# A change to a kernel

A Trainium2 kernel in Tile. Each change is traced through the code before it is run; then its result is given, and at the end why.

## The inputs

From the reference program:

~~~python
D_MODEL = 1024
BATCH = 1
SEQ = 1024
DEPTH = 2
DEC_BATCH = 8
DEC_SEQ = 8
PAST_LEN = 1024
PAGE_SIZE = 128
N_META = 16
N_EVEN = (DEPTH + 1) // 2
N_ODD = DEPTH // 2
D_SSM = D_MODEL // 2
SSM_GROUP = 16
N_SSM_GROUPS = D_SSM // SSM_GROUP
SSM_STATE = 64
HEAD_DIM = 64
N_Q_HEADS = (D_MODEL // 2) // HEAD_DIM
N_KV_HEADS = 2
GQ = N_Q_HEADS // N_KV_HEADS
D_Q = N_Q_HEADS * HEAD_DIM
D_KV = N_KV_HEADS * HEAD_DIM
D_IN_MIX = D_SSM + D_Q + 2 * D_KV
D_OUT_MIX = D_SSM + D_Q
WINDOW = 128
BLOCK = 128
N_BUCKETS = 32
MAX_DISTANCE = 128
CONV_DIM = D_MODEL
CONV_WIDTH = 31
D_FF = 2816
FFN_CONV_WIDTH = 3
EPS = 1e-6
NEG_INF = -1e30
kernel_name = 'hybrid_s5_swa_conformer_decode_step'
_first_inputs = setup_inputs
_narrow_inputs = setup_inputs
~~~

The reference program's inputs, by name, type and shape:

~~~text
x_prompt: float32 [1, 1024, 1024]
x_sample: float32 [8, 8, 1024]
state_ssm_re: float32 [1, 8, 32, 64]
state_ssm_im: float32 [1, 8, 32, 64]
cache_swa_k: float32 [1, 8, 128, 2, 64]
cache_swa_v: float32 [1, 8, 128, 2, 64]
state_conv: float32 [1, 8, 30, 1024]
state_ffn: float32 [2, 8, 2, 2816]
meta_tokens: float32 [16, 1024]
g_mix: float32 [2, 1024]
g_ffn: float32 [2, 1024]
g_final: float32 [1024]
w_in_mix: float32 [1, 1024, 1280]
ssm_lambda_re: float32 [1, 32, 64]
ssm_lambda_im: float32 [1, 32, 64]
ssm_log_step: float32 [1, 32]
ssm_b_re: float32 [1, 32, 64, 16]
ssm_b_im: float32 [1, 32, 64, 16]
ssm_c_re: float32 [1, 32, 16, 64]
ssm_c_im: float32 [1, 32, 16, 64]
ssm_d: float32 [1, 512]
ssm_w_glu: float32 [1, 512, 512]
ssm_b_glu: float32 [1, 512]
rel_bias: float32 [32, 8]
attn_sinks: float32 [1, 8]
w_out_mix: float32 [1, 1024, 1024]
conv_w_pw1: float32 [1, 1024, 2048]
conv_w_dw: float32 [1, 31, 1024]
conv_b_dw: float32 [1, 1024]
conv_ln_g: float32 [1, 1024]
conv_ln_b: float32 [1, 1024]
conv_w_pw2: float32 [1, 1024, 1024]
ffn_w_up: float32 [2, 1024, 5632]
ffn_w_conv: float32 [2, 3, 2816]
ffn_b_conv: float32 [2, 2816]
ffn_w_down: float32 [2, 2816, 1024]
~~~

## The kernel

This version passes the check below. Parts that the changes do not touch are left out, as marked.

~~~python
import math
from contextlib import ExitStack
import numpy as np
import concourse.bass as bass
import concourse.tile as tile
from concourse import mybir
from concourse._compat import with_exitstack
from concourse.masks import make_identity
F32 = mybir.dt.float32
F32R = mybir.dt.float32r
AF = mybir.ActivationFunctionType
OP = mybir.AluOpType
AX = mybir.AxisListType
PSUM = bass.MemoryType.PSUM
DRAM = bass.MemoryType.DRAM
P = 128
D = 1024
KT = D // P
DFF = 2816
NF = DFF // P
NMETA = 16
SEQ = 1024
DB = 8
DT = 8
HD = 64
WIN = 128
CW = 31
EPS = 1e-6
NEG = -1e30
INMIX = 1280
NK = 138
NKP = 130
# ... lines 33 to 38 stand in the diff
        self.n = n
        self.c = n // 2
        self.np = np_
        self.col0 = col0
        self.toks = [0, 128, 256, 384, n - 128]
class Weights:
    def __init__(self, nk, dma):
        self.nk = nk
        self.dma = dma
        n = -(-nk // 4)
        size = -(-nk // n)
        self.cuts = [(i * size, min(size, nk - i * size)) for i in range(n)]
        self.parts = {}
    def tiles(self, k):
        for i, (k0, n) in enumerate(self.cuts):
            if k0 <= k < k0 + n:
                hi, lo = self.parts[i]
                return hi[:, k - k0, :], lo[:, k - k0, :]
class Pair:
    def __init__(self, a, b):
        self.units = [a, b]
class Unit:
    def __init__(self, w, act, s, epi):
        self.w = w
        self.act = act
        self.s = s
        self.epi = epi
def dap(t, off, dims):
    return bass.AP(tensor=t.tensor, offset=t.offset + off, ap=dims)
class Trunk:
    def __init__(self, ctx, tc, a, o, stop=None, dbg=None):
        self.ctx, self.tc, self.nc = ctx, tc, tc.nc
        self.a, self.o = a, o
        self.A = Stream("A", 528, 528, 0)
        self.B = Stream("B", 576, 512, 528)
        self.bg = []
        self.dbg = dbg or {}
    def pools(self):
        tc, ctx = self.tc, self.ctx
        mk = lambda name, bufs=1, **k: ctx.enter_context(
            tc.tile_pool(name=name, bufs=bufs, reuse_waits="tile", **k))
        self.dram = ctx.enter_context(tc.tile_pool(name="dram", bufs=1, space=DRAM))
        self.psu = ctx.enter_context(tc.tile_pool(name="psu", bufs=3, space=PSUM))
        self.psb = ctx.enter_context(tc.tile_pool(name="psb", bufs=2, space=PSUM))
        self.const = mk("const")
        self.xa = mk("xa")
        self.xb = mk("xb")
        self.act = mk("act")
        self.wraw = mk("wraw", NRAW)
        self.wsp = mk("wsp", NSPL)
# ... lines 89 to 98 left out
        self.xbD = f("xbD", [P, KT * 576])
        self.xaD = f("xaD", [P, KT * 528])
        self.bD = f("bD", [8, P, 384])
    def right(self, name, bufs=1):
# ... lines 103 to 105 left out
    def small(self, shape, name="sm"):
        return self.tiny.tile(shape, F32, tag="s", name=name, padded_shape=[P, 16])
    def bank(self, name="bk"):
        return self.psb.tile([P, 512], F32, tag="b", name=name)
    def xtile(self, s, k):
        return (self.xA if s is self.A else self.xB)[:, k, :]
    def actpair(self, kind, k, n, rows=P):
        hi = self.act.tile([P, 576], F32R, tag=f"{kind}{k}h", name=f"{kind}{k}h")
        lo = self.act.tile([P, 576], F32R, tag=f"{kind}{k}l", name=f"{kind}{k}l")
        return hi[:, :n], lo[:, :n]
    def split(self, src, hi, lo, scale=None):
        nc = self.nc
        if scale is None:
            nc.scalar.copy(hi, src)
            nc.vector.tensor_tensor(lo, src, hi.bitcast(F32), op=OP.subtract)
        else:
            nc.scalar.activation(hi, src, AF.Copy, bias=0.0, scale=scale)
            nc.vector.scalar_tensor_tensor(lo, src, scale, hi.bitcast(F32), op0=OP.mult, op1=OP.subtract)
    def wblock(self, w2d, r0, nk, c0):
        def dma(raw, k0, n):
            r = r0 + k0 * P
            self.nc.sync.dma_start(raw[:, :n, :], w2d[r:r + n * P, c0:c0 + P].rearrange("(k p) m -> p k m", p=P))
        return Weights(nk, dma)
    def wblock_q(self, j):
        w = self.a["w_in_mix"][0]
        def dma(raw, k0, n):
            for h in range(2):
                c0 = 512 + h * 256 + j * HD
                self.nc.sync.dma_start(raw[:, :n, h * HD:(h + 1) * HD],
                                       w[k0 * P:(k0 + n) * P, c0:c0 + HD].rearrange("(k p) m -> p k m", p=P))
        return Weights(KT, dma)
    def wblock_oattn(self, m):
        w = self.a["w_out_mix"][0]
        def dma(raw, k0, n):
# ... lines 140 to 144 left out
    def plan(self, items):
# ... lines 146 to 148 left out
        for it in items:
            for u in (it.units if isinstance(it, Pair) else [it] if isinstance(it, Unit) else []):
                if u.w is not last:
                    last = u.w
                    u.w.p0 = len(self.pieces)
                    self.pieces += [(u.w, i) for i in range(len(u.w.cuts))]
    def load_to(self, n):
        while self.nl < min(n, len(self.pieces)):
            w, i = self.pieces[self.nl]
            raw = self.wraw.tile([P, 4, P], F32, tag="raw", name="raw")
            self.raws[self.nl] = raw
            w.dma(raw, *w.cuts[i])
            self.nl += 1
    def split_to(self, n):
        while True:
            self.load_to(self.ns + NRAW)
            if self.ns >= min(n, len(self.pieces)):
                break
            w, i = self.pieces[self.ns]
            k = w.cuts[i][1]
            hi = self.wsp.tile([P, 4, P], F32R, tag="whi", name="whi")
            lo = self.wsp.tile([P, 4, P], F32R, tag="wlo", name="wlo")
            w.parts[i] = (hi, lo)
            self.split(self.raws.pop(self.ns)[:, :k, :], hi[:, :k, :], lo[:, :k, :])
            self.ns += 1
    def run(self, items):
        for it in items:
            if not isinstance(it, (Unit, Pair)):
                it()
                continue
            units = it.units if isinstance(it, Pair) else [it]
            self.split_to(units[0].w.p0 + NSPL)
            for u, ps in zip(units, self.mm(units)):
                u.epi(ps)
    def mm(self, units):
        nc = self.nc
        acts, out = [], []
        for u in units:
            acts.append(u.act() if callable(u.act) else u.act)
            while len(acts[-1]) < u.w.nk:
                self.pump()
            out.append(self.psu.tile([P, 2, 512], F32, tag="u", name="pu"))
        nk = units[0].w.nk
        for k in range(nk):
            for u, act, ps in zip(units, acts, out):
                c = u.s.c
                hi, lo = act[k]
                whi, wlo = u.w.tiles(k)
                for pi, (wt, xt) in enumerate(((whi, hi), (whi, lo), (wlo, hi))):
# ... lines 198 to 209 stand in the diff
                    next(ent[0])
                except StopIteration:
                    self.bg.remove(ent)
                    break
    def add_bg(self, gen, rate=1.0):
        self.bg.append([gen, rate, 0.0])
    def drain_bg(self):
        while self.bg:
            self.pump()
    def rstd(self, ssq, out):
        nc = self.nc
        n = ssq.shape[-1]
        v = self.small([P, n], "v")
        nc.vector.tensor_scalar(v, ssq, 1.0 / D, EPS, op0=OP.mult, op1=OP.add)
        y = self.small([P, n], "y0")
        nc.gpsimd.tensor_tensor(y, v, self.mhalf[:, :n], op=OP.pow)
        t = self.small([P, n], "nt")
        nc.vector.tensor_tensor(t, y, y, op=OP.mult)
        nc.vector.tensor_tensor(t, t, v, op=OP.mult)
        nc.vector.tensor_scalar(t, t, -0.5, 1.5, op0=OP.mult, op1=OP.add)
        nc.vector.tensor_tensor(out, y, t, op=OP.mult)
    def tok_sums(self, s, acc):
        nc = self.nc
# ... lines 233 to 239 stand in the diff
        nc = self.nc
        ps = self.psu.tile([P, 2, 512], F32, tag="u", name="psum_r")
        flat = ps.rearrange("p a b -> p (a b)")
        for t, off in enumerate(s.toks):
            lo = 512 if t == 4 else off
            hi = min(off + P, s.n)
            nc.tensor.matmul(flat[:, lo:hi], r[:, t:t + 1].to_broadcast([P, P]),
                             self.ident[:, lo - off:hi - off], start=True, stop=True)
        if not keep:
            return flat[:, :s.n]
        R = self.tr.tile([P, 576], F32, tag=f"acc{s.name}", name="Rk", bufs=1)[:, :s.n]
        nc.scalar.copy(R, flat[:, :s.n])
        return R
    def make_h(self, s, R, gcol, kind, k0=0, k1=KT):
        nc = self.nc
        out = []
        for k in range(k0, k1):
            hf = self.t_tile(s.n, "hf")
            nc.vector.scalar_tensor_tensor(hf, self.xtile(s, k), self.pt[:, gcol + k:gcol + k + 1], R,
                                           op0=OP.mult, op1=OP.mult)
            hi, lo = self.actpair(kind, k, s.n)
            self.split(hf, hi, lo)
            out.append((hi, lo))
        return out
    def sq_acc(self, s, m, st):
        nc = self.nc
        if m == 0:
            st["acc"] = self.tr.tile([P, 576], F32, tag=f"acc{s.name}", name="acc", bufs=1)[:, :s.n]
            nc.scalar.activation(st["acc"], self.xtile(s, m), AF.Square)
            return
# ... lines 270 to 282 stand in the diff
            x = self.xtile(s, m)
            nc.vector.tensor_tensor(x.rearrange("p (a b) -> p a b", a=2), ps[:, :, :s.c],
                                    x.rearrange("p (a b) -> p a b", a=2), op=OP.add)
            if st is not None:
                self.sq_acc(s, m, st)
        return epi
    def constants(self):
        nc, c = self.nc, self.const
        self.ident = c.tile([P, P], F32, name="ident", tag="ident")
        self.ones = c.tile([P, P], F32, name="ones", tag="ones")
        self.onesm = c.tile([P, P], F32, name="onesm", tag="onesm")
        self.mhalf = c.tile([P, 16], F32, name="mhalf", tag="mhalf")
        self.pt = c.tile([P, 512], F32, name="pt", tag="pt")
        self.hbglu = c.tile([P, 4], F32, name="hbglu", tag="hbglu")
        self.hlng = c.tile([P, 8], F32, name="hlng", tag="hlng")
        self.hlnb = c.tile([P, 8], F32, name="hlnb", tag="hlnb")
        self.fhist = c.tile([P, NF, 2], F32, name="fhist", tag="fhist")
        self.fst = c.tile([P, 396], F32, name="fstt", tag="fstt")
        self.fin = c.tile([P, DB, 2, NF], F32, name="fin", tag="fin")
        make_identity(nc, self.ident)
        nc.gpsimd.memset(self.ones, 1.0)
        nc.gpsimd.memset(self.mhalf, -0.5)
    def load_x(self, s):
        nc, a = self.nc, self.a
        xp, xs, meta = a["x_prompt"][0], a["x_sample"].rearrange("b t d -> (b t) d"), a["meta_tokens"]
        kind = "a" if s is self.A else "y"
        self.xrow = []
        for t in range(5):
            for hf in range(2):
                i = 2 * t + hf
                v = self.act.tile([P, 576], F32, tag=f"{kind}{i // 2}{'hl'[i % 2]}", name="xrow")[:, :512]
                cs = slice(512 * hf, 512 * hf + 512)
                if s is self.A and t == 0:
                    nc.sync.dma_start(v[0:NMETA], meta[:, cs])
                    nc.sync.dma_start(v[NMETA:P], xp[0:P - NMETA, cs])
                elif s is self.B and t == 4:
                    nc.sync.dma_start(v[0:64], xp[960:1024, cs])
                    nc.sync.dma_start(v[64:128], xs[:, cs])
                else:
                    r0 = s.col0 + s.toks[t] - NMETA
                    nc.sync.dma_start(v, xp[r0:r0 + P, cs])
                self.xrow.append(v)
    def take_x(self, s):
        nc = self.nc
        x = self.area(s)[:, :, :s.n]
        if s is self.A:
            self.xA = x
        else:
            self.xB = x
        rows = self.xrow
        ssq = self.const.tile([P, 2, 5], F32, name="ssq" + s.name, tag="ssq" + s.name)
        for t, off in enumerate(s.toks):
            lo = 512 if t == 4 else off
            hi = min(off + P, s.n)
            for hf in range(2):
# ... lines 338 to 344 left out
                (nc.vector.tensor_copy if hf else nc.scalar.copy)(
                    x[:, 4 * hf:4 * hf + 4, lo:hi], f[:, :, lo - off:hi - off])
                yield
        sm = self.small([P, 5], "ssum")
        nc.vector.tensor_tensor(sm, ssq[:, 0], ssq[:, 1], op=OP.add)
        r = self.small([P, 5], "r0")
        self.rstd(sm, r)
        yield
        R = self.bcast(s, r, True)
# ... lines 354 to 356 left out
        for k in range(KT):
            out += self.make_h(s, R, self.pc["g_mix"], "a" if s is self.A else "y", k, k + 1)
            yield
    def load_params(self):
        nc, a = self.nc, self.a
        rows = [("g_mix", 16), ("g_ffn", 16), ("g_final", 8), ("ssm_b_glu", 4), ("ssm_d", 4),
                ("ffn_b_conv", 44), ("conv_b_dw", 8), ("conv_ln_g", 8), ("conv_ln_b", 8),
                ("ffn_w_conv", 132), ("conv_w_dw", 248)]
        self.pc = {}
        st = self.t_tile(512, "pst").rearrange("p (t f) -> p t f", t=4)
        r = 0
        for i, (name, n) in enumerate(rows):
            self.pc[name] = r
# ... lines 370 to 377 left out
    def take_params(self):
        nc = self.nc
        r, pc = self.npar, self.pc
# ... lines 381 to 385 left out
        for t, n, w in ((self.hbglu, "ssm_b_glu", 4), (self.hlng, "conv_ln_g", 8), (self.hlnb, "conv_ln_b", 8)):
            nc.gpsimd.tensor_scalar(t, self.pt[:, pc[n]:pc[n] + w], 0.5, None, op0=OP.mult)
    def area(self, s):
        if s is self.A:
            return self.xa.tile([P, KT, 552], F32, name="xA", tag="xA")
        return self.xb.tile([P, KT, 576], F32, name="xB", tag="xB")
    def spill(self, s):
        t, d = (self.xA, self.xaD) if s is self.A else (self.xB, self.xbD)
        self.nc.sync.dma_start(d.rearrange("p (k n) -> p k n", k=KT), t)
    def reload(self, s):
        t = self.area(s)[:, :, :s.n]
        d = self.xaD if s is self.A else self.xbD
        for h in range(2):
            self.nc.sync.dma_start(t[:, 4 * h:4 * h + 4], d.rearrange("p (k n) -> p k n", k=KT)[:, 4 * h:4 * h + 4])
        if s is self.A:
            self.xA = t
        else:
            self.xB = t
# ... lines 404 to 437 left out
    def prep_loads2(self):
        nc, a, pp = self.nc, self.a, self.prep
        for ri, bn in enumerate(("ssm_b_re", "ssm_b_im")):
# ... lines 441 to 443 left out
        for ri, cnm in enumerate(("ssm_c_re", "ssm_c_im")):
# ... lines 445 to 497 left out
    def s5_prep(self):
# ... lines 499 to 569 left out
        for _ in range(3):
# ... lines 571 to 591 left out
        for j in range(4):
# ... lines 593 to 617 left out
            dcol = self.pc["ssm_d"] + j
# ... lines 619 to 648 left out
            f1 = lambda ri: ta[:, ri, g4, :].unsqueeze(2).to_broadcast([P, 4, 9, 16])
            f2 = lambda ri: tb[:, ri, g4, :].unsqueeze(3).to_broadcast([P, 4, 9, 16])
            self.cmul(G, tt[:, 0], tt[:, 1], f1(0), f1(1), f2(0), f2(1), t1_, t2_)
# ... lines 652 to 654 left out
    def s5_main(self, gA):
# ... lines 656 to 659 left out
        SB = self.area(self.B)
# ... lines 661 to 700 left out
        def stage2(i):
            T, X, H = t_(i), x_(i), h_(i)
            g0 = 2 * i
            for ri in range(2):
                for gl in range(2):
                    V.tensor_tensor_scan(X[:, ri, gl], self.r8[:, g0 + gl:g0 + gl + 1].to_broadcast([P, NKP]),
# ... lines 707 to 710 left out
            hr, hi = H[:, 0, :, 1:NKP + 1], H[:, 1, :, 1:NKP + 1]
# ... lines 712 to 714 left out
            V.tensor_tensor(hi, co, X[:, 1], op=OP.mult)
            V.tensor_tensor(t1, si, X[:, 1], op=OP.mult)
            V.tensor_tensor(hi, hi, t2, op=OP.add)
            V.tensor_tensor(hr, hr, t1, op=OP.subtract)
            nc.scalar.copy(self.hf[:, :, g0:g0 + 2], H[:, :, :, NKP])
            for ri in range(2):
                nc.scalar.copy(H[:, ri, :, NKP:NK], self.h0[:, ri, :, g0:g0 + 2].rearrange("p b g -> p g b"))
# ... lines 722 to 776 left out
        for ri, (ps_, pp_) in enumerate((("ssm_re_s", "ssm_re_p"), ("ssm_im_s", "ssm_im_p"))):
            nc.sync.dma_start(dap(self.o[ps_], 0, [[P, P], [1, P]]), so[:, ri * P:(ri + 1) * P])
            nc.sync.dma_start(dap(self.o[pp_], 0, [[P, 16], [1, P]]), so[:16, 256 + ri * P:256 + (ri + 1) * P])
    def s5_gelu(self, s, j, kind, k0, out):
# ... lines 781 to 787 left out
        hi, lo = self.actpair(kind, k0 + j, s.n)
        self.split(gt, hi, lo)
        out.append((hi, lo))
# ... lines 791 to 835 left out
    def epi_v(self, s):
        def epi(ps):
            t = self.t_tile(s.n, "vst")
            self.nc.scalar.copy(t.rearrange("p (a b) -> p a b", a=2), ps[:, :, :s.c])
            self.add_bg(self.v_rows(s, t), 1)
# ... lines 841 to 861 left out
    def softmax_rows(self, pt, nq, nh, nk, sink, nsink):
        nc = self.nc
        V = nc.vector
        mx = self.small([P, 4], "mx")[:nq, :nh]
        V.tensor_reduce(mx, pt, axis=AX.X, op=OP.max)
        nm = self.small([P, 4], "nm")[:nq, :nh]
        V.scalar_tensor_tensor(nm, mx, -1.0, nsink[:nq], op0=OP.mult, op1=OP.min)
        es = self.small([P, 4], "es")[:nq, :nh]
        V.tensor_tensor(es, sink[:nq], nm, op=OP.add)
        sm = self.small([P, 4], "smx")[:nq, :nh]
# ... lines 872 to 881 left out
    def attn_blocks(self, tasks, at):
# ... lines 883 to 886 left out
        qs, live = {}, {}
# ... lines 888 to 896 left out
        for i in range(n + 3):
            if 0 <= i - 3:
                (c0, nq, kc0, nk, bcol, vsegs, oc), kv = todo[i - 3]
# ... lines 900 to 903 left out
                for k, (vt, ko, m) in enumerate(vsegs):
# ... lines 905 to 907 left out
            if 0 <= i - 2 < n:
                (c0, nq, kc0, nk, bcol, vsegs, oc), kv = todo[i - 2]
                d = live[i - 2]
                d["PT"] = []
                for k, (vt, ko, m) in enumerate(vsegs):
# ... lines 913 to 915 left out
                        nc.tensor.transpose(v[:, h, :], d["P"][:, h, ko:ko + m], self.ident[:nq, :nq])
                    t = ap.tile([P, 4, P], F32, name="PT", tag="PT", bufs=2)[:m, :, :nq]
                    nc.scalar.copy(t, v)
                    d["PT"].append(t)
                    yield
            if i < n:
                (c0, nq, kc0, nk, bcol, vsegs, oc), kv = todo[i]
                hs = slice(64 * kv, 64 * kv + 64)
                q = qs[i // 2]
                pt = ap.tile([P, 4, 256], F32, name="P", tag="P", bufs=2)[:nq, :, :nk]
                for pr in range(2):
                    ps = self.bank("sps")
                    v = ps.rearrange("p (h k) -> p h k", h=2)[:nq, :, :nk]
                    for hh in range(2):
                        nc.tensor.matmul(v[:, hh, :], q[hs, 2 * pr + hh, :], self.kT[hs, kc0:kc0 + nk],
                                         start=True, stop=True)
                    h0 = 4 * kv + 2 * pr
                    V.scalar_tensor_tensor(pt[:, 2 * pr:2 * pr + 2, :], v, HD ** -0.5,
                                           self.bias[:nq, h0:h0 + 2, bcol:bcol + nk], op0=OP.mult, op1=OP.add)
# ... lines 935 to 937 left out
                sm, es = self.softmax_rows(pt, nq, 4, nk, self.sink[:, sl], self.nsink[:, sl])
# ... lines 939 to 946 left out
    def attn_A(self, st):
        at = self.attn2.tile([P, 4, 576], F32, name="at", tag="at")
# ... lines 949 to 952 left out
        for b in range(1, 4):
            c0 = 16 + b * P
            tasks.append((c0, P, c0 - P, 256, 0, [(vA[:, b - 1], 0, P), (vA[:, b], P, P)], c0))
        yield from self.attn_blocks(tasks, at)
    def split_at(self, s, st, kind, k0):
        out = []
        for j in range(4):
            hi, lo = self.actpair(kind, k0 + j, s.n)
            self.split(st["at"][:, j, :s.n], hi, lo)
            out.append((hi, lo))
        st["atp"] = out
    def attn_B(self, st):
        nc, a = self.nc, self.a
        ap = self.attn2
        SB = self.area(self.B)
        at = self.attn2.tile([P, 4, 576], F32, name="at", tag="at")
# ... lines 969 to 972 left out
        for b in range(4):
            c0 = 528 + b * P
            tasks.append((c0, P, c0 - P, 256, 0, [(vA[:, 3] if b == 0 else vB[:, b - 1], 0, P), (vB[:, b], P, P)],
# ... lines 976 to 992 left out
        for grp in range(2):
# ... lines 994 to 997 left out
            kcs.append(kc)
            vcs.append(vc)
# ... lines 1000 to 1005 left out
        for grp in range(2):
# ... lines 1007 to 1021 left out
            kts.append(kt)
            vns.append(vn)
            yield
        pts, sums, trs = [], [], []
        for grp in range(2):
            kt = kts[grp]
            pt = ap.tile([P, 4, 256], F32, name="P", tag="P", bufs=2).rearrange("p a b -> p (a b)")[:, :272]
# ... lines 1029 to 1038 left out
            sums.append(self.softmax_rows(pt, P, 2, 136, self.sink_s, self.nsink_s))
            pts.append(pt)
# ... lines 1041 to 1044 left out
        for grp in range(2):
# ... lines 1046 to 1053 left out
            trs.append(t)
# ... lines 1055 to 1080 left out
    def epi_glu(self, s, m, g, kind, k0, out):
        def epi(ps):
# ... lines 1083 to 1087 left out
            hi, lo = g[m]
            nc.vector.tensor_tensor(t, hi.bitcast(F32), lo.bitcast(F32), op=OP.add)
            nc.vector.scalar_tensor_tensor(t, th, 1.0, t, op0=OP.add, op1=OP.mult)
            ohi, olo = self.actpair(kind, k0 + m, s.n)
            self.split(t, ohi, olo, scale=0.5)
            out.append((ohi, olo))
        return epi
    def ffn(self, layer, s, h, st):
        a = self.a
        wu, wd = a["ffn_w_up"][layer], a["ffn_w_down"][layer]
        ups, tail = [], []
        ys = {}
        g0 = 0
        gj = [0]
        for n in GROUPS:
            gj.append(gj[-1] + n)
        gate = {}
        for gi, n in enumerate(GROUPS):
            for j in range(gj[gi], gj[gi + 1]):
                ups.append(Unit(self.wblock(wu, 0, KT, j * P), h, s, self.epi_gate(layer, s, j, gate)))
                ups.append(Unit(self.wblock(wu, 0, KT, DFF + j * P), h, s, self.epi_up(layer, s, j, gate, ys)))
                if gi and j == gj[gi]:
                    ups += self.down(wd, s, gj[gi - 1], GROUPS[gi - 1], ys, None)
        tail = self.down(wd, s, gj[-2], GROUPS[-1], ys, st)
        return ups, tail
    def down(self, wd, s, j0, n, ys, st):
        return [Unit(self.wblock(wd, j0 * P, n, m * P), (lambda: [ys[j] for j in range(j0, j0 + n)]), s,
                     self.epi_res(s, m, st)) for m in range(KT)]
    def epi_gate(self, layer, s, j, gate):
        def epi(ps):
# ... lines 1118 to 1136 left out
            wc = lambda tap: self.pt[:, self.pc["ffn_w_conv"] + (layer * 3 + tap) * NF + j:][:, 0:1]
            bcol = self.pc["ffn_b_conv"] + layer * NF + j
# ... lines 1139 to 1145 left out
    def epi_up(self, layer, s, j, gate, ys):
        def epi(ps):
# ... lines 1148 to 1160 left out
            hi, lo = self.actpair("y", j % 8, s.n)
            self.split(y, hi, lo)
            ys[j] = (hi, lo)
# ... lines 1164 to 1166 left out
        st = self.t_tile(384, "fst")
# ... lines 1168 to 1176 left out
    def store_fstate(self, layer):
        nc = self.nc
        ps = self.bank("fps")
        fs = self.fst
        segs = ((0, 44), (44, 128), (172, 128), (300, 96))
        for i, (c0, n) in enumerate(segs):
            nc.tensor.transpose(ps[:n, i * P:(i + 1) * P], fs[:, c0:c0 + n], self.ident)
        so = self.t_tile(512, "fso")
        for i, (c0, n) in enumerate(segs):
            nc.scalar.copy(so[:n, i * P:(i + 1) * P], ps[:n, i * P:(i + 1) * P])
            o, off = (self.o["ffn_p"], layer * 44) if i == 0 else (self.o["ffn_s"], layer * 352 + c0 - 44)
            nc.sync.dma_start(dap(o, off * P, [[P, n], [1, P]]), so[:n, i * P:(i + 1) * P])
    def pw1(self, s, h, st):
        w = self.a["conv_w_pw1"][0]
        items = []
        hold = {}
        for j in range(KT):
# ... lines 1194 to 1197 left out
            def eg(ps, j=j):
# ... lines 1199 to 1205 left out
                nc.vector.scalar_tensor_tensor(gl[:, 30:30 + npp], th[:, :npp], 1.0, t[:, :npp],
                                               op0=OP.add, op1=OP.mult)
                if s is self.B:
                    sv = gl[:, 542:846].rearrange("p (b t) -> p b t", b=8)
                    nc.vector.scalar_tensor_tensor(sv[:, :, 30:38], th[:, 512:576].rearrange("p (b t) -> p b t", b=8),
                                                   1.0, t[:, 512:576].rearrange("p (b t) -> p b t", b=8),
                                                   op0=OP.add, op1=OP.mult)
                    nc.gpsimd.tensor_copy(self.cst[:, 0:240].rearrange("p (r j) -> p r j", r=30)[:, :, j],
                                          gl[:, 512:542])
                    nc.gpsimd.tensor_copy(
                        self.cst[:, 240:752].rearrange("p (b t j) -> p b t j", b=8, t=8)[:, :, :, j], sv[:, :, 30:38])
                else:
                    nc.gpsimd.tensor_copy(self.chist[:, j, :], gl[:, 528:558])
            items.append(Unit(self.wblock(w, 0, KT, j * P), h, s, ea))
            items.append(Unit(self.wblock(w, 0, KT, D + j * P), h, s, eg))
        return items
    def conv_prepare(self, s):
        nc, a = self.nc, self.a
        self.gl_ready = 0
        self.gl = self.cpool.tile([P, KT, 846], F32, name="gl", tag="gl")
        if s is self.A:
            nc.gpsimd.memset(self.gl[:, :, 0:30], 0.0)
            return
        nc.gpsimd.tensor_copy(self.gl[:, :, 0:30], self.chist)
        for b in range(DB):
            st = self.t_tile(256, "cst")
            nc.sync.dma_start(st[:120].rearrange("p (t f) -> p t f", t=2),
                              dap(a["state_conv"], b * 240 * P, [[P, 120], [120 * P, 2], [1, P]]))
            ps = self.bank("cps")
            for t in range(2):
                nc.tensor.transpose(ps[:, t * 120:(t + 1) * 120], st[:120, t * P:(t + 1) * P], self.ident[:120, :120])
            nc.scalar.copy(self.gl[:, :, 542 + 38 * b:542 + 38 * b + 30],
                           ps[:, :240].rearrange("p (r j) -> p j r", r=30))
        nc.sync.dma_start(dap(self.o["conv_s"], 0, [[30 * D, 8], [1, 22 * D]]),
                          dap(a["state_conv"], 8 * D, [[30 * D, 8], [1, 22 * D]]))
    def store_cstate(self):
        nc = self.nc
        cs = self.cst
        for c0, n, dst in ((0, 120, 0), (120, 120, 120)):
            ps = self.bank("cps")
            nc.tensor.transpose(ps[:n, :P], cs[:, c0:c0 + n], self.ident)
            so = self.t_tile(P, "cso")
            nc.scalar.copy(so[:n], ps[:n, :P])
            nc.sync.dma_start(dap(self.o["conv_p"], dst * P, [[P, n], [1, P]]), so[:n])
        for q in range(4):
            ps = self.bank("cps")
            nc.tensor.transpose(ps[:, :P], cs[:, 240 + q * P:240 + (q + 1) * P], self.ident)
            so = self.t_tile(P, "cso")
            nc.scalar.copy(so, ps[:, :P])
# ... lines 1255 to 1261 stand in the diff
        area = self.area(s)
        cv = [area[:, j, :s.n] for j in range(KT)]
        for j in range(KT):
            while self.gl_ready <= j:
                yield
            gl = self.gl[:, j]
            w = lambda i: self.pt[:, wd + i * KT + j:wd + i * KT + j + 1]
            b = self.pt[:, self.pc["conv_b_dw"] + j:][:, 0:1]
            npp = s.np
            acc = cv[j][:, :npp]
            nc.scalar.activation(acc, gl[:, 30:30 + npp], AF.Identity, bias=b, scale=w(30))
            if s is self.B:
                sv = gl[:, 542:846].rearrange("p (b t) -> p b t", b=8)
                sa = cv[j][:, 512:576].rearrange("p (b t) -> p b t", b=8)
                nc.scalar.activation(sa, sv[:, :, 30:38], AF.Identity, bias=b, scale=w(30))
            for i in range(30):
                V.scalar_tensor_tensor(acc, gl[:, i:i + npp], w(i), acc, op0=OP.mult, op1=OP.add)
                if s is self.B:
                    V.scalar_tensor_tensor(sa, sv[:, :, i:i + 8], w(i), sa, op0=OP.mult, op1=OP.add)
                if i % per == per - 1 or i == 29:
                    yield
        acc = self.cpool.tile([P, 576], F32, name="cacc", tag="cacc")[:, :s.n]
        V.tensor_tensor(acc, cv[0], cv[1], op=OP.add)
        for j in range(2, KT):
            V.tensor_tensor(acc, acc, cv[j], op=OP.add)
            if j % 2:
                yield
        yield
        mus = []
        for ch in range(2):
            ps = self.bank("mu")
            nc.tensor.matmul(ps[:, :s.c], self.onesm, acc[:, ch * s.c:(ch + 1) * s.c], start=True, stop=True)
            mus.append(ps[:, :s.c])
        for j in range(KT):
            for ch in range(2):
                sl = cv[j][:, ch * s.c:(ch + 1) * s.c]
                V.tensor_tensor(sl, sl, mus[ch], op=OP.subtract)
            if j == 0:
                acc = self.cpool.tile([P, 576], F32, name="cacc", tag="cacc")[:, :s.n]
                nc.scalar.activation(acc, cv[j], AF.Square)
            else:
                sq = self.t_tile(s.n, "csq")
                nc.scalar.activation(sq, cv[j], AF.Square)
                V.tensor_tensor(acc, acc, sq, op=OP.add)
            yield
        r = self.tok_sums(s, acc)
        yield
        R = self.bcast(s, r)
        rs = self.cpool.tile([P, 576], F32, name="cacc", tag="cacc")[:, :s.n]
        nc.scalar.copy(rs, R)
        yield
        for j in range(KT):
            z = cv[j]
            V.tensor_tensor(z, z, rs, op=OP.mult)
            nc.scalar.activation(z, z, AF.Identity, bias=self.hlnb[:, j:j + 1], scale=self.hlng[:, j:j + 1])
            th = self.t_tile(s.n, "zth")
            nc.scalar.activation(th, z, AF.Tanh)
            V.scalar_tensor_tensor(z, th, 1.0, z, op0=OP.add, op1=OP.mult)
# ... lines 1320 to 1332 stand in the diff
        r = self.tok_sums(s, st["acc"])
        for k in range(KT):
            x = self.xtile(s, k)
            nc.vector.tensor_scalar(x, x, self.pt[:, gc + k:gc + k + 1], None, op0=OP.mult)
            if not fast and k % 4 == 3:
                yield
        for t, off in enumerate(s.toks):
            ot = self.cpool.tile([P, D], F32, tag="ot", name="ot", bufs=2)
            for hf in range(2):
                ps = self.bank("ops")
                for kk in range(4):
                    nc.tensor.transpose(ps[:, kk * P:(kk + 1) * P], self.xtile(s, 4 * hf + kk)[:, off:off + P],
                                        self.ident)
                if hf:
                    nc.vector.tensor_scalar(ot[:, 512:1024], ps, r[:, t:t + 1], None, op0=OP.mult)
                else:
                    nc.scalar.mul(ot[:, 0:512], ps, r[:, t:t + 1])
            yp = self.o["y_prompt"][0]
            ysm = self.o["y_sample"].rearrange("b t d -> (b t) d")
            if s is self.A:
                r0, dst = {0: (16, yp[0:112]), 4: (112, yp[496:512])}.get(t, (0, yp[off - 16:off + 112]))
            else:
                r0, dst = (64, ysm) if t == 4 else (0, yp[512 + off:640 + off])
            nc.sync.dma_start(dst, ot[r0:r0 + dst.shape[0]])
            if not fast:
                yield
    def build(self):
        nc, a, tc = self.nc, self.a, self.tc
        A, B = self.A, self.B
        self.pools()
        self.ctx.enter_context(tc.manual_schedule())
        items = []
        add = items.append
        bg = lambda g, r: (lambda: self.add_bg(g(), r))
        self.h0A, self.h0B = [], []
        win = a["w_in_mix"][0]
        w2 = a["conv_w_pw2"][0]
        wg = a["ssm_w_glu"][0]
        wo = a["w_out_mix"][0]
        atA, atB = {}, {}
        def start():
            self.s5p = self.right("s5p")
            self.prep = self.right("prep")
            self.attn = tc.alloc_tile_pool(name="attn", bufs=1, reuse_waits="tile")
            self.kT = self.attn.tile([P, 1104], F32, name="kT", tag="kT")
            self.prep_loads()
            self.load_x(A)
            self.constants()
            self.load_params()
            self.load_to(NRAW)
            self.prep_loads2()
            self.s5_prep1()
            for _ in self.take_x(A):
                if len(self.h0A) == 0 and not hasattr(self, "ptdone"):
                    self.ptdone = True
                    self.take_params()
            self.load_x(B)
            self.add_bg(self.take_x(B), 1)
            self.add_bg(self.s5_prep(), 1)
        add(start)
        def in_units(s, h):
            us = [Unit(self.wblock(win, 0, KT, j * P), h, s, self.epi_u(s, j)) for j in range(4)]
            ks = [Unit(self.wblock(win, 0, KT, 1024), h, s, self.epi_k(s)),
                  Unit(self.wblock(win, 0, KT, 1152), h, s, self.epi_v(s))]
            return us, ks + [Unit(self.wblock_q(j), h, s, self.epi_q(s, j)) for j in range(4)]
        uA, kA = in_units(A, lambda: self.h0A)
        uB, kB = in_units(B, lambda: self.h0B)
        items += [Pair(uA[0], uA[1])] + uA[2:] + kA
        def close_prep():
            self.drain_bg()
            self.prep.release()
            self.attn2 = tc.alloc_tile_pool(name="attn2", bufs=1, reuse_waits="tile")
            self.add_bg(self.attn_setup(), 1)
        add(close_prep)
        gA, gB, yaA, yaB = [], [], [], []
        items += uB[:1]
        add(bg(lambda: self.s5_main(gA), 1))
        items += uB[1:2]
        add(bg(lambda: self.attn_A(atA), 1))
        items += uB[2:] + kB
        def gelu_b():
            for j in range(4):
                self.s5_gelu(B, j, "y", 4, gB)
                yield
        add(bg(gelu_b, 1))
        nstA, nstB = {}, {}
        for m in range(4):
            add(Unit(self.wblock(wg, 0, 4, m * P), gA, A, self.epi_glu(A, m, gA, "y", 0, yaA)))
        def free_s5():
            self.drain_bg()
            self.s5p.release()
            self.reload(A)
            self.reload(B)
        add(free_s5)
        for m in range(KT):
            add(Unit(self.wblock(wo, 0, 4, m * P), yaA, A, self.epi_res(A, m)))
        for m in range(4):
            add(Unit(self.wblock(wg, 0, 4, m * P), gB, B, self.epi_glu(B, m, gB, "y", 0, yaB)))
# ... lines 1431 to 1439 stand in the diff
        add(start_attn_b)
        pA, pB = {}, {}
        ups, tail = self.ffn(0, A, (lambda: nstA["h"]), pA)
        items += ups
        add(self.drain_bg)
        items += tail[:2]
        def after_attn():
            self.split_at(B, atB, "a", 0)
            self.reload(B)
            self.attn2.release()
            self.attn.release()
            self.cpool = self.right("cpool")
            self.cst = self.cpool.tile([P, 752], F32, name="cstt", tag="cstt")
            self.chist = self.cpool.tile([P, KT, 30], F32, name="chist", tag="chist")
            nc.gpsimd.memset(self.onesm, 1.0 / D)
            self.load_fstate(0)
# ... lines 1456 to 1493 stand in the diff
        ups, tail = self.ffn(1, B, (lambda: rB["h"]), zB)
        items += ups
        add(self.drain_bg)
        items += tail[:2] + [lambda: self.store_fstate(1)] + tail[2:]
        self.plan(items)
        self.run(items)
        for _ in self.final_out(B, zB, fast=True):
            pass
        self.cpool.release()
@with_exitstack
def tile_hybrid_trunk(ctx: ExitStack, tc: tile.TileContext, a: dict, o: dict):
    Trunk(ctx, tc, a, o).build()
_INS = ["x_prompt", "x_sample", "state_ssm_re", "state_ssm_im", "cache_swa_k", "cache_swa_v", "state_conv",
        "state_ffn", "meta_tokens", "g_mix", "g_ffn", "g_final", "w_in_mix", "ssm_lambda_re", "ssm_lambda_im",
        "ssm_log_step", "ssm_b_re", "ssm_b_im", "ssm_c_re", "ssm_c_im", "ssm_d", "ssm_w_glu", "ssm_b_glu",
        "rel_bias", "attn_sinks", "w_out_mix", "conv_w_pw1", "conv_w_dw", "conv_b_dw", "conv_ln_g", "conv_ln_b",
        "conv_w_pw2", "ffn_w_up", "ffn_w_conv", "ffn_b_conv", "ffn_w_down"]
_OUTS = [("y_prompt", (1, 1024, 1024)), ("y_sample", (8, 8, 1024)), ("ssm_re_p", (1, 1, 32, 64)),
         ("ssm_im_p", (1, 1, 32, 64)), ("swa_k_p", (1, 1, 128, 2, 64)), ("swa_v_p", (1, 1, 128, 2, 64)),
         ("conv_p", (1, 1, 30, 1024)), ("ffn_p", (2, 1, 2, 2816)), ("ssm_re_s", (1, 8, 32, 64)),
         ("ssm_im_s", (1, 8, 32, 64)), ("swa_k_s", (1, 8, 128, 2, 64)), ("swa_v_s", (1, 8, 128, 2, 64)),
         ("conv_s", (1, 8, 30, 1024)), ("ffn_s", (2, 8, 2, 2816))]
def shape_constants():
    n = 384
    dist = 255 - np.arange(n)
    big = np.maximum(dist, 16).astype(np.float32)
    large = 16 + (np.log(big / np.float32(16)) / np.float32(math.log(8.0)) * np.float32(16)).astype(np.int32)
    bucket = np.where(dist < 16, dist, np.minimum(large, 31))
    bucket = np.where((dist >= 0) & (dist < WIN), bucket, 32)
    onehot = (bucket[None, :] == np.arange(33)[:, None]).astype(np.float32)
    mask16 = (np.arange(P)[:, None] % 16 == np.arange(16)[None, :]).astype(np.float32)
    return {"c_onehot": onehot, "c_mask16": mask16}
def kernel(**inputs):
    import concourse.bacc as _bacc
    from concourse.bass_utils import run_bass_kernel_spmd as _run
    nc = _bacc.Bacc("TRN2", target_bir_lowering=False, num_devices=1)
    arrays, a, o = {}, {}, {}
    src = {n: np.ascontiguousarray(inputs[n]) for n in _INS}
    src.update(shape_constants())
    for name, v in src.items():
        arrays[f"in_{name}"] = v
        a[name] = nc.dram_tensor(f"in_{name}", v.shape, mybir.dt.from_np(v.dtype), kind="ExternalInput").ap()
    for name, shape in _OUTS:
        o[name] = nc.dram_tensor(f"out_{name}", shape, F32, kind="ExternalOutput").ap()
    with tile.TileContext(nc) as tc:
        tile_hybrid_trunk(tc, a, o)
    r = _run(nc, [arrays], core_ids=[0])
    return tuple(r.results[0][f"out_{name}"] for name, _ in _OUTS)
~~~

## The check

Each version is built for the chip and then run in the instruction-level simulator with its race detector on. The run must end, and the outputs must be finite and agree with the reference within bounds. A version can fail by a data race, a semaphore race, a deadlock, NaN or inf, wrong values, a read of memory that it has not written, or a refusal by the build. The simulator fills memory that was never written with NaN and refuses most reads of bytes that still belong to an earlier tile. Tile gives a tile its slot at its first write; tiles of one tag take their slots in the order in which the code first writes them, while other ready work may be reordered; a deadlock over slots is found when the kernel is built. The race detector takes semaphore waits and drains, with what follows from them, as order. Queue order serves between TensorE's matmuls and transposes, except in the row-tile case below; on another engine it does not order a compute instruction's write after an earlier compute instruction's read, whatever the distance. It also counts as data races, when nothing orders them, two engines on one PSUM bank and 32-partition quadrant, reads included; two matmuls from different row tiles of one tiling mode into one bank and quadrant; and two Pool instructions in which different Q7 cores both read or both write the same 16 partitions, the cores being counted from each operand's start partition. A wait on an engine's compute instruction covers its earlier compute instructions. Most reads of SBUF or PSUM bytes last written under another tensor's name are refused, padding included.

## Change 1, to the kernel above

~~~diff
--- before.py
+++ after.py
@@ -33,6 +33,8 @@
 GROUPS = (6, 6, 5, 5)
 NRAW = 4
 NSPL = 5
+RA = 1.0
+RB = 1.0
 class Stream:
     def __init__(self, name, n, np_, col0):
         self.name = name
@@ -198,12 +200,15 @@
                     for ch in range(2):
                         nc.tensor.matmul(ps[:, ch, :c], wt, xt[:, ch * c:(ch + 1) * c],
                                          start=(k == 0 and pi == 0), stop=(k == nk - 1 and pi == 2))
-            if k % 2 or k == nk - 1:
-                self.pump()
+            for u in units if len(units) == 1 else ():
+                for i, (k0, n) in enumerate(u.w.cuts):
+                    if k == k0 + n - 1:
+                        self.split_to(u.w.p0 + i + 1 + NSPL)
+            self.pump()
         return out
     def pump(self):
         for ent in list(self.bg):
-            ent[2] += ent[1]
+            ent[2] += 0.5 * ent[1]
             while ent[2] >= 1:
                 ent[2] -= 1
                 try:
@@ -233,7 +238,7 @@
         ps = self.psu.tile([P, 2, 512], F32, tag="u", name="psum_s")
         for t, off in enumerate(s.toks):
             nc.tensor.matmul(ps[:, 0, t:t + 1], acc[:, off:off + P], self.ones[:, 0:1], start=True, stop=True)
-        r = self.small([P, 5], "r")
+        r = self.const.tile([P, 5], F32, name="r" + s.name, tag="r" + s.name)
         self.rstd(ps[:, 0, 0:5], r)
         return r
     def bcast(self, s, r, keep=False):
@@ -270,13 +275,20 @@
         sq = self.t_tile(s.n, "sq")
         nc.scalar.activation(sq, self.xtile(s, m), AF.Square)
         nc.vector.tensor_tensor(st["acc"], st["acc"], sq, op=OP.add)
-    def norm_items(self, s, gcol, kind, st):
-        def f1():
-            st["r"] = self.tok_sums(s, st["acc"])
-        def f2():
-            R = self.bcast(s, st["r"])
-            st["h"] = self.make_h(s, R, gcol(), kind)
-        return f1, f2
+    def norm(self, s, gcol, kind, st, wait=4):
+        for _ in range(wait):
+            yield
+        r = self.tok_sums(s, st["acc"])
+        for _ in range(5):
+            yield
+        R = self.bcast(s, r, True)
+        yield
+        for k in range(KT):
+            st["h"] += self.make_h(s, R, gcol, kind, k, k + 1)
+            yield
+    def start_norm(self, s, gname, g0, kind, st):
+        st["h"] = []
+        self.add_bg(self.norm(s, self.pc[gname] + g0, kind, st), 2)
     def epi_res(self, s, m, st=None):
         def epi(ps):
             nc = self.nc
@@ -1255,7 +1267,7 @@
             for b in range(2):
                 nc.sync.dma_start(dap(self.o["conv_s"], ((2 * q + b) * 30 + 22) * D, [[P, 64], [1, P]]),
                                   so[64 * b:64 * b + 64])
-    def conv_bg(self, s, st, per=2):
+    def conv_bg(self, s, st, per=1):
         nc = self.nc
         V = nc.vector
         wd = self.pc["conv_w_dw"]
@@ -1320,13 +1332,16 @@
             yield
         st["z"] = cv
     def split_z(self, s, st, kind):
-        out = []
         for j in range(KT):
             hi, lo = self.actpair(kind, j, s.n)
             self.split(st["z"][j], hi, lo)
-            out.append((hi, lo))
-        st["zp"] = out
-        self.reload(s)
+            if j == KT - 1:
+                self.reload(s)
+            st["zp"].append((hi, lo))
+            yield
+    def start_z(self, s, st, kind):
+        st["zp"] = []
+        self.add_bg(self.split_z(s, st, kind), 1)
     def final_out(self, s, st, fast=False):
         nc = self.nc
         gc = self.pc["g_final"]
@@ -1431,9 +1446,9 @@
         add(lambda: self.split_at(A, atA, "a", 4))
         for m in range(KT):
             add(Unit(self.wblock_oattn(m), (lambda: atA["atp"]), A, self.epi_res(A, m, nstA)))
-        n1, n2 = self.norm_items(A, lambda: self.pc["g_ffn"], "a", nstA)
         yaBu = [Unit(self.wblock(wo, 0, 4, m * P), yaB, B, self.epi_res(B, m)) for m in range(KT)]
-        items += yaBu[:1] + [n1] + yaBu[1:3] + [n2] + yaBu[3:]
+        add(lambda: self.start_norm(A, "g_ffn", 0, "a", nstA))
+        items += yaBu
         def start_attn_b():
             self.spill(B)
             self.add_bg(self.attn_B(atB), 0.7)
@@ -1456,38 +1471,38 @@
         add(after_attn)
         items += tail[2:]
         obs = [Unit(self.wblock_oattn(m), (lambda: atB["atp"]), B, self.epi_res(B, m, pB)) for m in range(KT)]
-        n1, n2 = self.norm_items(A, lambda: self.pc["g_mix"] + KT, "y", pA)
-        items += [n1] + obs[:2] + [n2] + obs[2:]
+        add(lambda: self.start_norm(A, "g_mix", KT, "y", pA))
+        items += obs
         cA, cB = {}, {}
         def start_conv(s, st, rate):
             self.spill(s)
             self.add_bg(self.conv_bg(s, st), rate)
         add(lambda: self.conv_prepare(A))
         pw = self.pw1(A, (lambda: pA["h"]), cA)
-        n1, n2 = self.norm_items(B, lambda: self.pc["g_ffn"], "a", pB)
-        items += [n1] + pw[:1] + [n2] + pw[1:2] + [lambda: start_conv(A, cA, 0.6)] + pw[2:]
+        add(lambda: self.start_norm(B, "g_ffn", 0, "a", pB))
+        items += pw[:2] + [lambda: start_conv(A, cA, RA)] + pw[2:]
         qA, qB = {}, {}
         ups, tail = self.ffn(0, B, (lambda: pB["h"]), qB)
         items += ups
         add(self.drain_bg)
-        items += tail[:2] + [lambda: self.split_z(A, cA, "a"), lambda: self.store_fstate(0)] + tail[2:]
+        items += [lambda: self.start_z(A, cA, "a")] + tail[:2] + [lambda: self.store_fstate(0)] + tail[2:]
         p2 = [Unit(self.wblock(w2, 0, KT, m * P), (lambda: cA["zp"]), A, self.epi_res(A, m, qA)) for m in range(KT)]
-        n1, n2 = self.norm_items(B, lambda: self.pc["g_mix"] + KT, "y", qB)
-        items += [n1] + p2[:1] + [n2] + p2[1:]
+        add(lambda: self.start_norm(B, "g_mix", KT, "y", qB))
+        items += p2
         add(lambda: self.conv_prepare(B))
         pw = self.pw1(B, (lambda: qB["h"]), cB)
-        n1, n2 = self.norm_items(A, lambda: self.pc["g_ffn"] + KT, "a", qA)
-        items += [n1] + pw[:1] + [n2] + pw[1:2] + [lambda: start_conv(B, cB, 0.75)] + pw[2:]
+        add(lambda: self.start_norm(A, "g_ffn", KT, "a", qA))
+        items += pw[:2] + [lambda: start_conv(B, cB, RB)] + pw[2:]
         add(self.store_cstate)
         rA, rB = {}, {}
         ups, tail = self.ffn(1, A, (lambda: qA["h"]), rA)
         items += ups
         add(self.drain_bg)
-        items += tail[:2] + [lambda: self.split_z(B, cB, "a")] + tail[2:4]
+        items += [lambda: self.start_z(B, cB, "a")] + tail[:4]
         items += [Unit(self.wblock(w2, 0, KT, m * P), (lambda: cB["zp"]), B, self.epi_res(B, m, rB))
                   for m in range(KT)]
-        n1, n2 = self.norm_items(B, lambda: self.pc["g_ffn"] + KT, "a", rB)
-        items += [n1] + tail[4:5] + [n2] + tail[5:]
+        add(lambda: self.start_norm(B, "g_ffn", KT, "a", rB))
+        items += tail[4:]
         add(lambda: self.load_fstate(1))
         add(lambda: self.add_bg(self.final_out(A, rA), 0.25))
         zB = {}
~~~

### Trace

1. The hunks, in order.
- `RA`, `RB` = 1.0: new rates for `conv_bg`.
- `mm`: `pump()` runs after every k; single units call `split_to` at the end of each weight cut (tags `whi`, `wlo`, `raw`).
- `pump`: credit per call is halved.
- `tok_sums`: `r` moves from tag `s` to const tags `rA`/`rB`, one slot each.
- `norm_items` becomes the background generator `norm`, with `bcast(..., True)` (tag `acc{s}`); `st["h"]` fills gradually.
- `conv_bg`: `per=1`.
- `split_z` becomes a generator; `reload(s)` runs at j = 7.
- `build`: the four norm sites of layer 0 and the two later ones use `start_norm`; `start_z` moves ahead of `tail[:2]`.

2. Pump rates. A rate-1 generator now steps every second pump, and an 8-k unit has 8 pumps, so 4 steps as before. Units with odd nk differ by half a step. `norm` at rate 2 steps once per pump: pumps 1-4 idle, pump 5 `tok_sums`, pumps 6-9 idle, pump 10 `bcast`, pumps 11-18 `make_h` for k = 0..7.

3. Weight slots (`wsp`, NSPL = 5). Take a unit with two cuts, p0 = 10. `run` splits pieces up to 14. After k = 3, `split_to(16)` splits piece 15, the sixth, into the slot of piece 10. All matmuls of piece 10 (k = 0..3) are traced before that call. After k = 7, `split_to(17)` puts piece 16 into the slot of piece 11, also finished. The next unit has p0 = 12 and asks for 17, a no-op. After a `Pair` (pieces 0-3, no inner calls), p0 = 4 asks for 9, reusing slots of 0-3. Never more than five pieces with untraced readers exist.

4. PSUM tag `u` (3 slots). `tok_sums` and `bcast` now allocate inside `mm`'s pump, while the unit's `pu` is open. Does a fourth tile wait on an open `pu`? With `norm` alone: in `yaBu` (4 pumps per unit) `psum_s` falls in unit 1 and `psum_r` in unit 2. Each is read out in the same step (`rstd`, `nc.scalar.copy(R, ...)`). One or two allocations per unit leave two other slots, both with traced readers. `pu`, `psum_s` and `psum_r` are separate tiles, hence separate banks, so `start=True` in one clears no bits of the others. `conv_bg` did the same from the background already, and its two allocations plus `pu` make exactly three.

5. Could `norm` and the tail of `conv_bg` overlap, giving three extra allocations in one unit? `conv_bg(A)` has 8 × 30 = 240 tap steps first. `norm(B)` ends 18 pumps after its start, within `pw[2]`. No overlap.

6. `conv_bg` holds the PSUM view `R = self.bcast(s, r)` only until `nc.scalar.copy(rs, R)` in the same step. It holds `mus` (both `psb` slots) over 8 yields as before; `norm` uses no `bank`.

7. Tag `acc{s}` with `keep=True`. `Rk` takes the single slot of `st["acc"]`. The last reader of `acc` is the `tok_sums` matmul, traced five pumps earlier. `Rk` is read until pump 18. The next `acc` of the same stream must be written later than that:
- `nstA`: 32 pumps in `yaBu`; next `accA` in the FFN tail.
- `pA`: `obs` has 8 units; next `accA` in `p2`.
- `pB`, `qA`: `pw` has 128 pumps.
- `qB`: next `accB` is in the `w2` units of B.
- `rB`: `tail[4:]` has 4 × 5 = 20 pumps, at least 18; next `accB` in the last tail.
Each site closes.

8. Tags `rA`/`rB`. `norm` and `conv_bg` read `r` once, in `bcast`. `final_out(A)` holds `rA` over its yields; the concurrent work is `ffn(1, B)`, with no `tok_sums(A)`. `rstd` writes all five columns before any read.

9. Activation tags written by `norm`.
- `nstA` writes `a0..7`. `atA["atp"]` in `a4..7` was last read by units ahead of `start_norm`; `yaBu` reads `yaB` in `y`.
- `pA` writes `y`, after `tail[2:]`; `obs` reads `a0..3`.
- `pB` writes `a`, after `obs`; `pw` reads `y`.
- `qB` writes `y`, after the tail; `p2` reads `a`.
- `qA` writes `a`, after `p2`.
- `rB` writes `a`, after the `w2` units; `tail[4:]` reads `y`.
No slot is overwritten with readers still untraced. `nstA` ends at pump 18 of 32, before `start_attn_b`.

10. Partial lists. `while len(acts[-1]) < u.w.nk: self.pump()` holds a consumer until the list is full. `st["h"] += ...` extends in place, and `start_norm` creates the list before any consumer lambda runs. `self.pc` is read in `start_norm`, after `start`.

11. `start_z(A)`. It runs after `drain_bg`, so `st["z"]` is set. Its tags `a0..7` held `pB["h"]`, read only by `ups`, all traced. Down units inside the tail read `ys` in `y`. Eight steps at 0.5 take 16 pumps, the fourth unit of a 40-pump tail. The tail writes xB only; `reload(A)` is traced after the last `split` and before `p2` touches xA.

12. `start_z(B)`. `tail[:4]` gives 20 pumps. j = 7 and `reload(B)` land on pump 16, and the generator ends at pump 18. `epi_res(B)` fetches `xtile` inside `epi`, after the reload. `tail[:4]` works on xA, reloaded earlier.

13. Spill timing. `start_conv(A)` follows `pw[:2]`; `pw[0]` needs all of `pA["h"]`, so every read of xA by `make_h` is traced before the area is taken over. The same holds for B with `qB`. `norm(B)` reads xB during `conv_bg(A)`, a different area. `tok_sums` for `qA` comes only after `p2`.

14. Transient tiles. `make_h`'s `hf` now interleaves between epilogues. `pw1`'s `hold` and `gate` may carry a tile from one unit to the next, and `norm` adds up to 8 `t_tile` allocations within `pw[1]`. The body of `t_tile` and of `ea` is left out. With `per=1`, `conv_bg`'s `csq`/`zth` phase shifts relative to the FFN units. From pump counts: `pw[2:]` gives 112 pumps and `ups` gives 352 + 8 × 17 = 488, so 300 steps against about 270 needed. `drain_bg` covers any rest.

15. Background in `yaBu` and the early phases steps at a half-unit offset from before. Generators such as `s5_main` and `attn_A` depend on units by position; per unit the step count is unchanged at 4. Their bodies are mostly left out.

16. Space. Two `[P, 5]` const tiles are added; the growth is small.

17. Weighing. No printed line yields a certain fault. The riskiest new accesses are `Rk` in `acc{s}`, closed by the 20 ≥ 18 pump count and the list wait in `mm`, and the early `split_to`, closed by `k == k0 + n - 1`. The open risk is a slot deadlock on transient tiles during `pw[1]`, resting on omitted lines. The forecast is a pass.

Verdict before the run: it passes the check (chance of passing: 72 in 100).

### Result

The version passed the check.

## Why change 1 passed

A near version deadlocked:

~~~text
DeadlockException: Deadlock detected!
Tile psc_610 (needed by I-611, InstMatmult from kernel.py::551) is waiting for a slot of tag 'b' of pool 'psb' (bufs=2); all of that tag's slots are held by psc_603, xps_583.
Tile whi_575 (needed by I-577, InstTensorCopy from kernel.py::121) is waiting for a slot of tag 'whi' (without tag= or offset=, a tile's tag is its name) of pool 'wsp' (bufs=5); all of that tag's slots are held by whi_438, whi_450, whi_456, whi_563, whi_569.
[cut]
~~~

From that version to this one:

~~~diff
--- before.py
+++ after.py
@@ -201,5 +201,5 @@
                         nc.tensor.matmul(ps[:, ch, :c], wt, xt[:, ch * c:(ch + 1) * c],
                                          start=(k == 0 and pi == 0), stop=(k == nk - 1 and pi == 2))
-            for u in units:
+            for u in units if len(units) == 1 else ():
                 for i, (k0, n) in enumerate(u.w.cuts):
                     if k == k0 + n - 1:
~~~

The early `split_to` in `mm` was the weakest place. Tag `whi` has five slots (`bufs=5`), and a slot frees only after the matmuls that read it. This rule comes from the code and the message.

For a single unit, `split_to(u.w.p0 + i + 1 + NSPL)` adds one piece per finished cut. The guard `for u in units if len(units) == 1 else ()` skips the call for `Pair(uA[0], uA[1])`.

Without the guard, `run` has split pieces 0-4. At k = 3 the first unit asks for 6, and the second (p0 = 2) asks for 8. Three new pieces (5, 6, 7) then meet two finished ones (0, 2). Piece 7 finds pieces 1, 3, 4, 5, 6 live. The spacing of the names matches: `whi_575` waits on `whi_438`, `whi_450`, `whi_456`, `whi_563`, `whi_569`.

Pieces 1 and 3 are read only by the k = 4..7 matmuls, which are traced later. Those likely queue behind I-611, which waits for a `b` slot held by `psc_603` and `xps_583`. The readers of those tiles likely sit behind the blocked copy I-577. The cut message does not show this link.

A deadlock found at build gives no program. The passing version on a chip: not run.

The trace in hindsight. The forecast was right. Step 3 decided it, with "`Pair` (pieces 0-3, no inner calls)", but it never tested a `Pair` without the guard. Step 17 credits only `k == k0 + n - 1`, which the deadlocking version also has; `len(units) == 1` is needed too.

Step 1: "the four norm sites of layer 0 and the two later ones" is false; two sites take layer-0 gains (`nstA`, `pB`, offset 0) and four take layer-1 gains (`pA`, `qB`, `qA`, `rB`, offset `KT`).

Step 6: "over 8 yields" is false; the last read of `mus` precedes the eighth yield, so 7.

Step 14: "up to 8 `t_tile` allocations within `pw[1]`" is false; `make_h` runs on pumps 11-18 and `pw[1]` covers 9-16, so 6.

Step 15: "a half-unit offset" is false; a rate-1 generator added between units still steps after k = 1, 3, 5, 7. The count of 4 holds only for 8-k units; 4-k units (such as `yaBu` and the GLU units) give 2 steps, as before.

Steps 14 and 15, and the length of `obs` in step 7, rested on left-out lines. The pass settles the transient-tile doubt for this build.

To carry over. When a prefetch into a fixed-slot tag moves inside a compute loop, count pieces requested against pieces finished at each call. Do it separately for every path that interleaves two units, since each unit's offset assumes that all earlier pieces are done.
